# A change to a kernel

A Trainium2 kernel in raw Bass. Each change is traced through the code before it is run; then its result is given, and at the end why.

## The inputs

From the reference program:

~~~python
D_MODEL = 1024
BATCH = 1
SEQ = 512
DEPTH = 1
HEAD_DIM = 64
MIX_WIDTH = D_MODEL
ATTN_WIDTH = MIX_WIDTH // 2
FOURIER_WIDTH = MIX_WIDTH - ATTN_WIDTH
N_FOURIER_GROUPS = FOURIER_WIDTH // HEAD_DIM
N_Q_HEADS = ATTN_WIDTH // HEAD_DIM
Q_PER_KV = 4
N_KV_HEADS = N_Q_HEADS // Q_PER_KV
KV_WIDTH = N_KV_HEADS * HEAD_DIM
IN_PROJ_WIDTH = FOURIER_WIDTH + ATTN_WIDTH + 2 * KV_WIDTH
WINDOW = 128
BLOCK = 128
N_BUCKETS = 32
MAX_DISTANCE = 128
N_EXPERTS = 16
CAPACITY_FACTOR = 2
D_EXPERT = 1024
N_ADA = 6
EPS = 1e-6
DEPTH_2 = 2
BLOCK_Q = 128
NORM_EPS = 1e-6
MLA_HEADS = 8
MLA_Q_RANK = 256
MLA_KV_RANK = 128
MLA_NOPE = 64
MLA_ROPE = 32
MLA_V = 64
ROPE_BASE = 10000.0
DIFF_HEADS = 4
DIFF_QK = 64
DIFF_V = 2 * DIFF_QK
DIL_CONFIGS = ((128, 1), (512, 4), (2048, 16))
DIL_GROUPS = len(DIL_CONFIGS)
DIL_HEADS_PER_GROUP = 4
SB_HEADS = 4
D_FF = 2816
CONV_WIDTH = 3
EVEN_IN = sum(EVEN_SPLITS)
EVEN_OUT = MLA_HEADS * MLA_V + DIFF_HEADS * DIFF_V
SB_QKV = SB_HEADS * HEAD_DIM
def setup_inputs(seed=0):
    out = dict(first_inputs(seed))
    for name, value in second_inputs(seed + 1).items():
        if name != "x":
            out[name + "_2"] = value
    return out
def setup_inputs(seed=0):
    import zlib
    import numpy as np
    out = dict(_drawn_inputs(seed))
    spreads = {}
    factors = {'norm_mix_g': 8.0,
     'norm_ffn_g': 5.161,
     'b_fourier': 2.827,
     'q_norm_g': 8.0,
     'k_norm_g': 8.0,
     'sink': 8.0,
     'ev_cq_g_2': 6.716,
     'ev_ckv_g_2': 3.635,
     'ev_lam_k2_2': 34.176,
     'ffn_conv_b_2': 16.749,
     'ev_lam_q1_2': 8.0,
     'ev_lam_k1_2': 8.0,
     'ev_lam_q2_2': 5.296,
     'ev_subln_g_2': 8.0,
     'ev_post_g_2': 6.221,
     'od_pre_g_2': 5.303,
     'od_post_g_2': 6.708,
     'ffn_pre_g_2': 3.275,
     'ffn_post_g_2': 4.685}
    for name, (base, spread) in spreads.items():
        noise = np.random.default_rng([zlib.crc32(name.encode()), seed]).standard_normal(out[name].shape)
        drawn = base * np.exp(spread * noise) if base else spread * noise
        out[name] = __import__('jax').numpy.asarray(drawn.astype(out[name].dtype))
    for name, factor in factors.items():
        out[name] = (out[name] * factor).astype(out[name].dtype)
    return out
~~~

## The kernel

This version passes the check below. Parts that the changes do not touch are left out, as marked.

~~~python
import math
from contextlib import ExitStack
import numpy as np
import concourse.bass as bass
from concourse import mybir
F32 = mybir.dt.float32
ALU = mybir.AluOpType
ACT = mybir.ActivationFunctionType
AX_X = mybir.AxisListType.X
P = 128
S = 512
TT = S // P
D = 1024
DT = D // P
HD = 64
EPS = 1e-6
NEG = -1e30
N_HEADS, KV_HEADS = 8, 2
WIN = 128
N_BUCKETS, MAX_DIST = 32, 128
BIAS_W = 512
N_EXP, CAP, D_EXP = 16, 64, 1024
PAIRS = N_EXP // 2
MLA_H, NOPE, ROPE, VD = 8, 64, 32, 64
DIFF_H, DIFF_V = 4, 128
LAM_INIT = 0.8 - 0.6 * math.exp(-0.3 * 0)
DILS = ((128, 1), (512, 4), (2048, 16))
DIL_H = 4
SB_H = 4
D_FF = 2816
FT = D_FF // P
RING = 8
SLAB = 2048
ADA_C = 6 * D // SLAB
VEC_GROUPS = [
# ... lines 36 to 43 left out
def vec_columns():
    at = {}
    for g, group in enumerate(VEC_GROUPS):
        r = 0
        for name, n, off in group:
            at.setdefault(name, g * P + r - off)
            r += n
    return at
def slopes(n):
    return [float(np.float32(2.0 ** (-8.0 * i / n))) for i in range(1, n + 1)]
# ... lines 54 to 85 left out
    norm = 1 / math.sqrt(S * HD)
# ... lines 87 to 108 left out
def build(nc, t, out, CONST_AT, stop=99):
    VEC = vec_columns()
    with ExitStack() as ctx:
        def sb(name, shape):
            return ctx.enter_context(nc.sbuf_tensor(name, shape, F32))
        sems = {}
        def sem(name):
            if name not in sems:
                sems[name] = ctx.enter_context(nc.semaphore(name))
            return sems[name]
        ring = sb("ring", [P, RING, SLAB])
        xT = sb("xT", [P, DT, S])
        hT = sb("hT", [P, DT, S])
        const = sb("const", [P, t["const"].shape[1]])
        vec = sb("vec", [P, len(VEC_GROUPS) * P])
        mod = sb("mod", [P, 48])
        gain1, gain2 = sb("gain1", [P, DT]), sb("gain2", [P, DT])
        small = sb("small", [P, 96])
        SQ = 3
        square = sb("square", [P, SQ, S])
        root = sb("root", [P, TT])
        root_diag = sb("root_diag", [P, S])
        rstd = sb("rstd", [P, 2, S])
        normed = rstd
        WORK = 20000
        work = sb("work", [P, WORK])
        bank = [ctx.enter_context(nc.psum_tensor(f"bank{i}", [P, S], F32)) for i in range(8)]
        bias_dram = nc.dram_tensor("bias_rows", (N_HEADS, BIAS_W), F32, kind="Internal").ap()
        def cst(name):
            a, w = CONST_AT[name]
            return const[:, a:a + w]
        ident, ones, head_ones = cst("ident"), cst("ones"), cst("head_ones")
        rel, causal = cst("rel"), cst("causal")
        ymix = hT
        def col(name, i=0):
            return vec[:, VEC[name] + i:VEC[name] + i + 1]
        class Area:
            def __init__(self, at=0):
                self.at = at
            def take(self, *shape):
                n = int(np.prod(shape))
                v = work[:, self.at:self.at + n]
                self.at += n
                assert self.at <= WORK, self.at
                if len(shape) == 1:
                    return v
                names = "abcd"[:len(shape)]
                return v.rearrange(f"p ({' '.join(names)}) -> p {' '.join(names)}",
                                   **{x: s for x, s in zip(names, shape)})
        eps_col = small[:, 0:1]
# ... lines 159 to 170 left out
        x_tok = a.take(TT, D)
# ... lines 172 to 175 left out
        ADA_BANK = [0, 6, 7]
# ... lines 177 to 245 left out
        out_ff = a.take(DT, S)
# ... lines 247 to 250 left out
        def slab_view(g):
            return ring[:, g % RING, :]
        def plan(pieces, used, count):
            g = len(slabs)
            slabs.append((pieces, used, count))
            slot_count[g % RING] += 16 * len(pieces)
            loaded_at[g] = slot_count[g % RING]
            return g
        def plan_cols(w, c0, n, used, count):
            kt = w.shape[0] // P
            v = slab_view(len(slabs))[:, 0:kt * n].rearrange("p (k n) -> p k n", k=kt)
            g = plan([(v, w[:, c0:c0 + n].rearrange("(k p) n -> p k n", p=P))], used, count)
            return g, v
        def plan_rows(w, k0, nk, used, count):
            n = w.shape[1]
            v = slab_view(len(slabs))[:, 0:nk * n].rearrange("p (k n) -> p k n", k=nk)
            g = plan([(v, w[k0 * P:(k0 + nk) * P, :].rearrange("(k p) n -> p k n", p=P))], used, count)
            return g, v
        def loaded(eng, g):
            eng.wait_ge(slot_loaded[g % RING], loaded_at[g])
        w_ada = t["w_ada"][0]
        ada_w = []
        def plan_ada(c):
            for k in range(DT):
                v = slab_view(len(slabs))
                ada_w.append((plan([(v, w_ada[P * k:P * k + P, SLAB * c:SLAB * c + SLAB])], sem("ada_used"), len(ada_w) + 1), v))
# ... lines 277 to 305 left out
        E_SLABS = 12
        MOE_N = N_EXP * E_SLABS
        def moe_source(e, w):
            if w < 8:
                m = t["w_gate"] if w % 2 == 0 else t["w_up"]
                k0 = w // 2
            else:
                m = t["w_down"]
                k0 = w - 8
            return m[0, e][k0 * 2 * P:(k0 + 1) * 2 * P, :].rearrange("(k p) n -> p k n", p=P)
# ... lines 316 to 327 left out
        def plan_ffn(i):
            up, down = [], []
            wu, wd = t["ffn_w_up_2"][i], t["ffn_w_down_2"][i]
            for j in range(FT):
                v = slab_view(len(slabs)).rearrange("p (k b c) -> p k b c", k=DT, b=2)
                pieces = [(v[:, :, b, :], wu[:, D_FF * b + P * j:D_FF * b + P * j + P]
                           .rearrange("(k p) n -> p k n", p=P)) for b in range(2)]
                up.append((plan(pieces, sem(f"up{i}_done"), 2 * (j + 1)), v))
            for j in range(FT // 2):
                down.append(plan_rows(wd, 2 * j, 2, sem(f"down{i}_used"), j + 1))
            return up, down
# ... lines 339 to 346 left out
        def half(v, i, n=HD):
            return v[n * (i % 2):n * (i % 2) + n]
# ... lines 349 to 387 left out
        WIN_A = ("win", win_units, HD ** -0.5, s1, [pt1[:, i, :] for i in range(2)], [[0], [1]], [[2], [3]], [4, 5])
        MLA_A = ("mla", mla_units, (NOPE + ROPE) ** -0.5, s2, [pt2[:, i, :] for i in range(2)], [[0], [1]], [[2], [3]], [4, 5])
        DIFF_A = ("diff", diff_units, 64 ** -0.5, s2_diff, [pt2[:, i, :] for i in range(2)], [[0, 1], [2, 3]], [[4], [5]], [6, 7])
        DIL_A = ("dil", dil_units, HD ** -0.5, s3, pt3, [[0, 1, 2]], [[3, 4, 5]], [6, 7])
# ... lines 392 to 395 left out
        def att_end(name, what):
            n = {a[0]: len(a[1]) for a in (WIN_A, MLA_A, DIFF_A, DIL_A)}[name]
            return sem(f"att_{what}"), FIRST_UNIT[name] + n
# ... lines 399 to 471 left out
            def seen(value):
                dve.wait_ge(sem("dve_link"), value)
# ... lines 474 to 514 left out
                        first_there = mark(dve.tensor_scalar(p0, p0, st_rec[:, v % 2, 0:1], None, ALU.mult))
                        seen(max(neg_there, first_there))
                        o = dve.scalar_tensor_tensor(p0, s[:, v % s.shape[1], S:S + w], st_rec[:, v % 2, 1:2], p0, ALU.mult, ALU.add)
                    else:
                        o = dve.tensor_scalar(p0, p0, st_rec[:, v % 2, 0:1], None, ALU.mult)
                    o.then_inc(sem("att_probs"), 1)
        NORMS = [("mix", 8, 1, 8, 0), ("qk", 5, 5, 5, 0), ("ffn", 8, 1, 8, 0), ("evpre", 8, 1, 8, 0), ("c", 3, 2, 2, 0),
                 ("sub", 4, 4, 4, 0), ("evpost", 8, 1, 0, 8), ("fpre0", 8, 1, 8, 0), ("fpost0", 8, 1, 0, 8),
                 ("odpre", 8, 1, 8, 0), ("odpost", 8, 1, 0, 8), ("fpre1", 8, 1, 8, 0), ("fpost1", 8, 1, 0, 8)]
        BEFORE = {x[0]: tuple(sum(y[c] for y in NORMS[:i]) for c in range(1, 5)) for i, x in enumerate(NORMS)}
        WIDE = [x[0] for x in NORMS if x[0] not in ("qk", "c", "sub")]
        def scaled(name, n=1):
            return sem("norm_scaled"), BEFORE[name][2] + n
        def added(name, k=DT):
            return sem("x_added"), BEFORE[name][3] + k
        def rms_act(act, name, norms):
            s0, n0, _, _ = BEFORE[name]
            i = 0
            for n, (srcs, _, inv) in enumerate(norms):
                for x in srcs:
                    if i >= SQ:
                        act.wait_ge(sem("norm_summed"), s0 + i - SQ + 1)
                    act.activation(square[:, i % SQ, :], x, ACT.Square).then_inc(sem("norm_squared"), 1)
                    i += 1
                act.wait_ge(sem("norm_summed"), s0 + i)
                if n >= 2:
                    act.wait_ge(*scaled(name, n - 1))
                act.activation(rstd[:, n % 2, :], bank[6 + n % 2][:, :], ACT.Sqrt, scale=inv, bias=eps_col)\
                   .then_inc(sem("norm_root"), 1)
        def rms_pe(pe, name, norms):
            s0, n0, _, _ = BEFORE[name]
            i = 0
            for n, (srcs, m, _) in enumerate(norms):
                if n >= 2:
                    pe.wait_ge(sem("norm_root"), n0 + n - 1)
                for j in range(len(srcs)):
                    pe.wait_ge(sem("norm_squared"), s0 + i + 1)
                    pe.matmul(bank[6 + n % 2][:, :], m, square[:, i % SQ, :], start=(j == 0), stop=(j == len(srcs) - 1))\
                      .then_inc(sem("norm_summed"), 1)
                    i += 1
        def rms_dve(dve, name, n, scale_tiles):
            n0 = BEFORE[name][1]
            dve.wait_ge(sem("norm_root"), n0 + n + 1)
            dve.reciprocal(rstd[:, n % 2, :], rstd[:, n % 2, :]).then_inc(sem("norm_inverse"), 1)
            dve.wait_ge(sem("norm_inverse"), n0 + n + 1)
            for o, x, g in scale_tiles:
                e = dve.scalar_tensor_tensor(o, x, g, rstd[:, n % 2, :], ALU.mult, ALU.mult)
            e.then_inc(sem("norm_scaled"), 1)
        def wide_square(act, name, k, x):
            s0 = BEFORE[name][0]
            if k >= SQ:
                act.wait_ge(sem("norm_summed"), s0 + k - SQ + 1)
            act.activation(square[:, k % SQ, :], x, ACT.Square).then_inc(sem("norm_squared"), 1)
        def wide_root(act, name):
            s0, n0, _, _ = BEFORE[name]
            act.wait_ge(sem("norm_summed"), s0 + DT)
            act.activation(root[:, :], bank[6][:, 0:TT], ACT.Sqrt, scale=1.0 / D, bias=eps_col)\
               .then_inc(sem("norm_root"), 1)
        def wide_sum(pe, name, k):
            s0 = BEFORE[name][0]
            pe.wait_ge(sem("norm_squared"), s0 + k + 1)
            for i in range(TT):
                mm = pe.matmul(bank[6][:, i:i + 1], square[:, k % SQ, P * i:P * i + P], ones[:, 0:1],
                               start=(k == 0 and i == 0), stop=(k == DT - 1), skip_group_check=True)
            mm.then_inc(sem("norm_summed"), 1)
        def wide_spread(pe, name):
            n = WIDE.index(name)
            pe.wait_ge(sem("norm_diag"), n + 1)
            pe.matmul(bank[7][:, :], ones, root_diag[:, :], start=True, stop=True).then_inc(sem("norm_spread"), 1)
        def wide_diag(dve, name):
            n, n0 = WIDE.index(name), BEFORE[name][1]
            dve.wait_ge(sem("norm_root"), n0 + 1)
            dve.reciprocal(root[:, :], root[:, :]).then_inc(sem("norm_inverse"), 1)
            dve.wait_ge(sem("norm_inverse"), n0 + 1)
            for i in range(TT):
                e = dve.tensor_scalar(root_diag[:, P * i:P * i + P], ident, root[:, i:i + 1], None, ALU.mult)
            e.then_inc(sem("norm_diag"), 1)
            dve.wait_ge(sem("norm_spread"), n + 1)
        def wide_scale(dve, name, gain):
            wide_diag(dve, name)
            for k in range(DT):
                dve.scalar_tensor_tensor(hT[:, k, :], xT[:, k, :], gain(k), bank[7][:, :], ALU.mult, ALU.mult)\
                   .then_inc(sem("norm_scaled"), 1)
        def add_normed_dve(dve, name, src, gain):
            wide_diag(dve, name)
            t0 = BEFORE[name][3]
            for k in range(DT):
                if k >= 2:
                    dve.wait_ge(*added(name, k - 1))
                dve.scalar_tensor_tensor(normed[:, k % 2, :], src[:, k, :], gain(k), bank[7][:, :], ALU.mult, ALU.mult)\
                   .then_inc(sem("norm_tile"), 1)
                dve.wait_ge(sem("norm_tile"), t0 + k + 1)
                dve.tensor_tensor(xT[:, k, :], xT[:, k, :], normed[:, k % 2, :], ALU.add).then_inc(sem("x_added"), 1)
        def norm_x_act(act, name, ready):
            for k in range(DT):
                act.wait_ge(*ready(k))
                wide_square(act, name, k, xT[:, k, :])
            wide_root(act, name)
        def norm_x_pe(pe, name):
            for k in range(DT):
                wide_sum(pe, name, k)
            wide_spread(pe, name)
        def out_norm_act(act, step, name, o):
            for k in range(DT):
                copy_out(act, step, k, 4, o[:, k, :], P, S)
                act.wait_ge(sem(f"{step}_copied"), k + 1)
                wide_square(act, name, k, o[:, k, :])
            wide_root(act, name)
        q1_tiles = [q1[:, i, :] for i in range(4)]
        NORM_QK = [([x], head_ones, 1.0 / HD) for x in q1_tiles + [k1]]
        NORM_C = [([cq[:, 0, :], cq[:, 1, :]], ones, 1.0 / 256), ([ckv], ones, 1.0 / 128)]
        NORM_SUB = [([ymix[:, 4 + h, :]], ones, 1.0 / DIFF_V) for h in range(DIFF_H)]
        def project_pe(pe, name, banks, tiles, ready=None, norm=None):
            for i, (g, st, mv, m, w) in enumerate(tiles):
                loaded(pe, g)
                if i >= len(banks):
                    pe.wait_ge(sem(f"{name}_copied"), i - len(banks) + 1)
                for kt in range(len(st)):
                    if ready and i == 0:
                        pe.wait_ge(*ready(kt))
                    mm = pe.matmul(bank[banks[i % len(banks)]][0:m, 0:w], st[kt], mv[kt], start=(kt == 0),
                                   stop=(kt == len(st) - 1))
                mm.then_inc(sem(f"{name}_done"), 1)
                if norm and i >= 1:
                    wide_sum(pe, norm, i - 1)
            if norm:
                wide_sum(pe, norm, len(tiles) - 1)
                wide_spread(pe, norm)
        def features(gv, src, c0, n=P):
            g, v = gv
            kt = v.shape[1]
            return (g, [v[:, k, c0:c0 + n] for k in range(kt)], [src[:, k, :] for k in range(kt)], n, S)
        def tokens(gv, src, i, c0, n):
            g, v = gv
            kt = v.shape[1]
            return (g, [src[:, k, P * i:P * i + P] for k in range(kt)], [v[:, k, c0:c0 + n] for k in range(kt)], P, n)
        def copy_out(eng, name, i, nb, o, m, w, scale=1.0):
            eng.wait_ge(sem(f"{name}_done"), i + 1)
            src = bank[i % nb][0:m, 0:w]
            eng.activation(o, src, ACT.Copy, scale=scale).then_inc(sem(f"{name}_copied"), 1)
        in1_tiles = ([tokens(in_u[j], hT, i, 0, 256) for j in range(2) for i in range(TT)]
                     + [(g, [v[:, k, r, :] for k in range(DT)], [hT[:, k, :] for k in range(DT)], P, S)
# ... lines 657 to 674 left out
        SB_COL = [0, 512, 896, 1152]
        def sb_part(v, kt):
            return v[:, SB_COL[kt]:SB_COL[kt] + S - P * kt]
        block = ctx.enter_context(nc.Block())
        def sb_scores_pe(pe, h):
            if h:
                pe.wait_ge(sem("sb_keep"), h)
            for kt in range(TT):
                w = S - P * kt
                pe.matmul(bank[kt][:, 0:w], half(sk3, h)[:, h // 2, P * kt:P * kt + P],
                          half(sq3, h)[:, h // 2, P * kt:S], start=True, stop=True).then_inc(sem("sb_scores"), 1)
        def sb_after_pe(pe, h):
            pe.wait_ge(sem("sb_keep"), h + 1)
            for kt in reversed(range(TT)):
                if kt == 0 and h:
                    pe.wait_ge(sem("sb_out"), h)
                w = S - P * kt
                lk = sb_lk[h % 2]
                mm = pe.matmul(bank[4 + kt][:, 0:w], cst("later_keys"), sb_part(lk, kt), start=True, stop=(kt == TT - 1))
                for k2 in range(kt + 1, TT):
                    mm = pe.matmul(bank[4 + kt][:, P * (k2 - kt):w], ones, sb_part(lk, k2), start=False, stop=(k2 == TT - 1))
                mm.then_inc(sem("sb_after"), 1)
        def sb_values_pe(pe, h):
            pe.wait_ge(sem("sb_weights"), h + 1)
            for kt in range(TT):
                mm = pe.matmul(bank[4][0:HD, P * kt:S], sv3[:, kt, HD * h:HD * h + HD], sb_part(sb_a[h % 2], kt),
                               start=(kt == 0), stop=(kt == TT - 1))
            mm.then_inc(sem("sb_pv"), 1)
        def sb_log_act(act, h):
            t = sb_t[h % 2]
            if h >= 2:
                act.wait_ge(sem("sb_keep"), h - 1)
            for kt in range(TT):
                act.wait_ge(sem("sb_scores"), TT * h + kt + 1)
                act.activation(sb_part(t, kt), bank[kt][:, 0:S - P * kt], ACT.Abs).then_inc(sem("sb_abs"), 1)
            act.wait_ge(sem("sb_abs"), TT * h + TT)
            act.activation(t, t, ACT.Exp, scale=-1.0).then_inc(sem("sb_small"), 1)
            act.wait_ge(sem("sb_small"), h + 1)
            act.activation(t, t, ACT.Ln, bias=1.0).then_inc(sem("sb_log"), 1)
        def sb_exp_act(act, h):
            act.wait_ge(sem("sb_sum"), h + 1)
            act.activation(sb_a[h % 2], sb_a[h % 2], ACT.Exp).then_inc(sem("sb_exp"), 1)
        def sb_out_act(act, h):
            act.wait_ge(sem("sb_pv"), h + 1)
            act.activation(half(ymix, h)[:, 2 + h // 2, :], bank[4][0:HD, :], ACT.Copy).then_inc(sem("sb_out"), 1)
# ... lines 720 to 734 left out
        def sb_sum_dve(dve, h):
            if h >= 2:
                dve.wait_ge(sem("sb_pv"), h - 1)
            for kt in reversed(range(TT)):
                dve.wait_ge(sem("sb_after"), TT * h + TT - kt)
                o = dve.tensor_tensor(sb_part(sb_a[h % 2], kt), bank[4 + kt][:, 0:S - P * kt], sb_part(sb_lb[h % 2], kt), ALU.add)
            o.then_inc(sem("sb_sum"), 1)
        def sb_weights_dve(dve, h):
            dve.wait_ge(sem("sb_exp"), h + 1)
            for kt in range(TT):
                d = sb_part(sb_a[h % 2], kt)[:, 0:P]
                o = dve.tensor_tensor(d, d, cst("strict"), ALU.mult)
            o.then_inc(sem("sb_weights"), 1)
        @block.sync
        def _(sp):
            sp.dma_start(x_tok, t["x"][0].rearrange("(i p) d -> p i d", p=P)).then_inc(sem("x_loaded"), 16)
            sp.dma_start(const[:, :], t["const"]).then_inc(sem("const_loaded"), 16)
            def load(g):
                pieces, _, _ = slabs[g]
                if g >= RING:
                    _, used, count = slabs[g - RING]
                    sp.wait_ge(used, count)
                for o, i in pieces:
                    sp.dma_start(o, i).then_inc(slot_loaded[g % RING], 16)
            sp.wait_ge(sem("vec_loaded"), 16 * sum(len(g) for g in VEC_GROUPS))
            for g in range(RING):
                load(g)
            for g in range(RING, MOE_0):
                load(g)
            if stop >= 6:
                def moe_load(e, w, m):
                    slot = (MOE_0 + m) % RING
                    sp.dma_start(ring[:, slot, :].rearrange("p (k n) -> p k n", k=2), moe_source(e, w))\
                      .then_inc(slot_loaded[slot], 16)
                for m in range(RING):
                    _, used, count = slabs[MOE_0 - RING + m]
                    sp.wait_ge(used, count)
                    moe_load(0, m, m)
                with sp.Fori(0, PAIRS - 1) as i:
                    for s in range(2 * E_SLABS):
                        sp.wait_ge(sem("moe_used"), i * (2 * E_SLABS) + (s + 1))
                        moe_load(i * 2 + (RING + s) // E_SLABS, (RING + s) % E_SLABS, RING + s)
                for s in range(2 * E_SLABS - RING):
                    m = MOE_N - 2 * E_SLABS + RING + s
                    sp.wait_ge(sem("moe_used"), m - RING + 1)
                    moe_load(m // E_SLABS, m % E_SLABS, m)
            if stop >= 7:
                for g in range(MOE_0 + MOE_N, len(slabs)):
                    if stop < 8 and g > ev_out[-1][0]: break
                    if stop < 9 and g > ffn_w[0][1][-1][0]: break
                    if stop < 10 and g > od_out[-1][0]: break
                    load(g)
            sp.wait_ge(sem("y_copied"), 2 * TT)
            sp.dma_start(out[0].rearrange("(i p) d -> p i d", p=P), x_tok).then_inc(sem("y_stored"), 16)
            sp.wait_ge(sem("y_stored"), 16)
        @block.gpsimd
        def _(pool):
            for o, name in ((qg_col, "q_norm_g"), (kg_col, "k_norm_g")):
                for b in range(2):
                    pool.dma_start(o[HD * b:HD * b + HD], t[name].rearrange("a n -> n a")).then_inc(sem("gain_loaded"), 16)
            pool.dma_start(subln_g, t["ev_subln_g_2"].rearrange("a n -> n a")).then_inc(sem("gain_loaded"), 16)
            pool.dma_start(sink_b, t["sink"].to_broadcast([P, N_HEADS])).then_inc(sem("gain_loaded"), 16)
            for i, name in enumerate(("ev_lam_q1_2", "ev_lam_k1_2", "ev_lam_q2_2", "ev_lam_k2_2")):
                pool.dma_start(lam_b[:, i, :], t[name].to_broadcast([P, HD])).then_inc(sem("lam_loaded"), 16)
            if stop >= 2:
                pool.wait_ge(sem("x_turned"), DT)
                pool.wait_ge(sem("lam_used"), 1)
                pool.wait_ge(sem("vec_turned"), len(VEC_GROUPS))
                pool.memset(chan_w, 0.0).then_inc(sem("chan_zero"), 1)
                pool.wait_ge(sem("chan_zero"), 1)
                pool.memset(relb[N_BUCKETS:N_BUCKETS + 1], 1.0).then_inc(sem("mask_row"), 1)
                pool.dma_start(wf[0:HD].rearrange("c (g d) -> c g d", g=8), t["w_fourier"][0].rearrange("g c d -> c g d"))\
                    .then_inc(sem("wf_loaded"), 16)
                pool.dma_start(relb[0:N_BUCKETS], t["rel_bias"]).then_inc(sem("relb_loaded"), 16)
                pool.wait_ge(sem("four_done"), TT)
                pool.wait_ge(sem("mask_row"), 1)
                pool.memset(mod_row[:, 1:ADA_C, :], 0.0).then_inc(sem("rest_zero"), 1)
            if stop >= 5:
                pool.wait_ge(sem("out1_done"), DT)
                pool.dma_start(w_rt, t["w_router"][0].rearrange("(k p) e -> p k e", p=P)).then_inc(sem("router_loaded"), 16)
        @block.tensor
        def _(pe):
            pe.wait_ge(sem("const_loaded"), 16)
            pe.wait_ge(sem("vec_loaded"), 16 * sum(len(g) for g in VEC_GROUPS))
            for g, group in enumerate(VEC_GROUPS):
                n = sum(x[1] for x in group)
                if g >= 2:
                    pe.wait_ge(sem("vec_copied"), g - 1)
                pe.transpose(bank[g % 2][:, 0:n], vec_row[0:n, g, :], ident[0:n, 0:n]).then_inc(sem("vec_turned"), 1)
            pe.wait_ge(sem("x_loaded"), 16)
            for k in range(DT):
# ... lines 826 to 833 left out
            def ada_slab(m):
                loaded(pe, ada_w[m][0])
                s = m % DT
                for j in range(TT):
                    mm = pe.matmul(bank[ADA_BANK[m // DT]][32 * j:32 * j + 1, :], silu_c[:, s:s + 1],
                                   ada_w[m][1][:, S * j:S * j + S], start=(s == 0), stop=(s == DT - 1))
                mm.then_inc(sem("ada_used"), 1)
            def ada_turn(c):
                pe.wait_ge(sem("ada_row"), c + 1)
                for q in range(TT):
                    mm = pe.transpose(bank[ADA_BANK[c]][:, P * q:P * q + 97], mod_row[0:97, c, P * q:P * q + P],
                                      ident[0:97, 0:97])
                mm.then_inc(sem("ada_turned"), 1)
            for m in range(DT):
                ada_slab(m)
            ada_turn(0)
            wide_spread(pe, "mix")
            project_pe(pe, "in1", [0, 1, 2, 3], in1_tiles, ready=lambda k: (sem("h1_ready"), k + 1))
            if stop >= 2:
                rms_pe(pe, "qk", NORM_QK)
                pe.wait_ge(sem("wf_loaded"), 16)
                pe.wait_ge(sem("in1_copied"), len(in1_tiles))
                cd = cst("chan_dft")
# ... lines 857 to 926 left out
                def moe_loaded(i, m):
                    slot = (MOE_0 + m) % RING
                    pe.wait_ge(slot_loaded[slot], i * (16 * 2 * E_SLABS // RING) + (moe_base[slot] + 16 * (m // RING + 1)))
                    return ring[:, slot, :].rearrange("p (k n) -> p k n", k=2)
# ... lines 931 to 970 left out
                            pe.wait_ge(sem("scattered"), i * DT + (k - 1))
                        pe.matmul(bank[(7, 2)[k % 2]][:, :], y_e[:, P * k:P * k + P], g_T, start=True, stop=True)\
                          .then_inc(sem("scatter_done"), 1)
                    pe.wait_ge(sem("scattered"), i * DT + DT)
# ... lines 975 to 1010 left out
            def ffn_pe(i):
                norm_x_pe(pe, f"fpre{i}")
                up, down = ffn_w[i]
                for j, (g, v) in enumerate(up):
                    loaded(pe, g)
                    for b in range(2):
                        if j >= 3:
                            pe.wait_ge(sem(f"up{i}_conv"), 2 * (j - 3) + b + 1)
                        for k in range(DT):
                            if j == 0 and b == 0:
                                pe.wait_ge(*scaled(f"fpre{i}", k + 1))
                            mm = pe.matmul(bank[2 * (j % 3) + b][:, :], v[:, k, b, :], hT[:, k, :], start=(k == 0), stop=(k == DT - 1))
                        mm.then_inc(sem(f"up{i}_done"), 1)
                pe.wait_ge(sem(f"up{i}_conv"), 2 * FT)
                for j, (g, v) in enumerate(down):
                    loaded(pe, g)
                    pe.wait_ge(sem(f"up{i}_act"), 2 * j + 2)
                    for k2 in range(2):
                        k = 2 * j + k2
                        for m in range(DT):
                            mm = pe.matmul(bank[m][:, :], v[:, k2, P * m:P * m + P], ff[:, k, :], start=(k == 0), stop=(k == FT - 1))
                    mm.then_inc(sem(f"down{i}_used"), 1)
                pe.wait_ge(sem(f"down{i}_copied"), DT)
                norm_x_pe(pe, f"fpost{i}")
            if stop >= 8:
                ffn_pe(0)
            if stop >= 9:
                norm_x_pe(pe, "odpre")
                project_pe(pe, "odin", [0, 1, 2, 3], odin_tiles, ready=lambda k: scaled("odpre", k + 1))
# ... lines 1040 to 1052 left out
                pe.wait_ge(sem("sb_out"), SB_H)
                project_pe(pe, "out3", [0, 1, 2, 3],
                           [features(gv, ymix, P * c) for gv in od_out for c in range(4)],
                           norm="odpost")
            if stop >= 10:
                ffn_pe(1)
            pe.wait_ge(sem("x_final"), 1)
            for i in range(TT):
                for j in range(2):
                    n = 2 * i + j
                    if n >= 4:
                        pe.wait_ge(sem("y_copied"), n - 3)
                    for k in range(4):
                        mm = pe.transpose(bank[n % 4][:, P * k:P * k + P], xT[:, 4 * j + k, P * i:P * i + P], ident)
                    mm.then_inc(sem("y_turned"), 1)
        @block.scalar
        def _(act):
            flat = {n: t[n] for n in VEC}
            for g, group in enumerate(VEC_GROUPS):
                r = 0
                for name, n, off in group:
# ... lines 1074 to 1078 left out
            for g, group in enumerate(VEC_GROUPS):
                n = sum(x[1] for x in group)
                act.wait_ge(sem("vec_turned"), g + 1)
                act.activation(vec[:, P * g:P * g + n], bank[g % 2][:, 0:n], ACT.Copy).then_inc(sem("vec_copied"), 1)
            act.wait_ge(sem("vec_copied"), len(VEC_GROUPS))
            act.activation(silu_c, vec[:, VEC["c"]:VEC["c"] + DT], ACT.Silu).then_inc(sem("silu_c"), 1)
            for k in range(DT):
                act.wait_ge(sem("x_turned"), k + 1)
                act.activation(xT[:, k, :], bank[2 + k % 4][:, :], ACT.Copy).then_inc(sem("x_copied"), 1)
            act.wait_ge(sem("lam_dots"), 1)
            act.activation(lam_t[:, 2:4], lam_t[:, 0:2], ACT.Exp).then_inc(sem("lam_exp"), 1)
            act.wait_ge(sem("eps_set"), 1)
            norm_x_act(act, "mix", lambda k: (sem("x_copied"), k + 1))
            def ada_rows(c):
                act.wait_ge(sem("rest_zero" if c else "rows_zero"), 1)
                act.wait_ge(sem("ada_used"), DT * (c + 1))
                for j in range(TT):
                    r = act.activation(mod_row[32 * j:32 * j + 1, c, :], bank[ADA_BANK[c]][32 * j:32 * j + 1, :], ACT.Copy)
                r.then_inc(sem("ada_row"), 1)
# ... lines 1098 to 1167 left out
            if stop >= 7:
# ... lines 1169 to 1173 left out
                for h in range(MLA_H):
                    act.wait_ge(sem("mlaq_done"), 2 * h + 1)
                    act.activation(q_mla[0:96, h, :], bank[h % 2][0:96, :], ACT.Copy).then_inc(sem("mlaq_copied"), 1)
                for h in range(MLA_H):
                    act.wait_ge(sem("mlak_done"), h + 1)
                    act.activation(k_mla[0:NOPE, h, :], bank[h % 4][0:NOPE, :], ACT.Copy).then_inc(sem("mlak_copied"), 1)
                for i in range(TT):
                    act.wait_ge(sem("mlak_done"), MLA_H + i + 1)
                    act.activation(v_mla[:, i, :], bank[(MLA_H + i) % 4][:, :], ACT.Copy).then_inc(sem("mlak_copied"), 1)
                attention_act(act, MLA_A)
                attention_act(act, DIFF_A)
# ... lines 1185 to 1187 left out
            def ffn_act(i):
                norm_x_act(act, f"fpre{i}", lambda k: added(("evpost", "odpost")[i], k + 1))
                cb, cw = VEC["ffn_conv_b_2"] + 44 * i, VEC["ffn_conv_w_2"] + 132 * i
                for j in range(FT):
                    for b in range(2):
                        f = FT * b + j
                        n = 2 * j + b
                        act.wait_ge(sem(f"up{i}_done"), n + 1)
                        if j >= 2:
                            act.wait_ge(sem(f"up{i}_act"), j - 1)
                        act.activation(conv[:, j % 2, b, :], bank[2 * (j % 3) + b][:, :], ACT.Identity,
                                       scale=vec[:, cw + 88 + f:cw + 89 + f], bias=vec[:, cb + f:cb + f + 1])\
                           .then_inc(sem(f"up{i}_tap"), 1)
                    act.wait_ge(sem(f"up{i}_conv"), 2 * j + 1)
                    act.activation(conv[:, j % 2, 0, :], conv[:, j % 2, 0, :], ACT.Silu).then_inc(sem(f"up{i}_silu"), 1)
                for m in range(DT):
                    act.wait_ge(sem(f"down{i}_used"), FT // 2)
                    act.activation(out_ff[:, m, :], bank[m][:, :], ACT.Copy).then_inc(sem(f"down{i}_copied"), 1)
                for m in range(DT):
                    act.wait_ge(sem(f"down{i}_copied"), m + 1)
                    wide_square(act, f"fpost{i}", m, out_ff[:, m, :])
                wide_root(act, f"fpost{i}")
            if stop >= 8:
                ffn_act(0)
            if stop >= 9:
                norm_x_act(act, "odpre", lambda k: added("fpost0", k + 1))
                sq_at = len(odin_out) - TT - 4
# ... lines 1215 to 1223 left out
                    if h + 2 < SB_H:
                        sb_log_act(act, h + 2)
                    sb_out_act(act, h)
                out_norm_act(act, "out3", "odpost", out_odd)
            if stop >= 10:
                ffn_act(1)
            for n in range(2 * TT):
                act.wait_ge(sem("y_turned"), n + 1)
                act.activation(x_tok[:, n // 2, S * (n % 2):S * (n % 2) + S], bank[n % 4][:, :], ACT.Copy)\
                   .then_inc(sem("y_copied"), 1)
        @block.vector
        def _(dve):
            links = [0]
            def mark(ins):
                links[0] += 1
                ins.then_inc(sem("dve_link"), 1)
                return links[0]
            def link(ins):
                dve.wait_ge(sem("dve_link"), mark(ins))
            dve.memset(eps_col, EPS).then_inc(sem("eps_set"), 1)
            dve.memset(mod_row[:, 0, :], 0.0).then_inc(sem("rows_zero"), 1)
            dve.wait_ge(sem("lam_loaded"), 64)
# ... lines 1246 to 1248 left out
            link(dve.tensor_tensor(lam_t[:, 4:5], lam_t[:, 3:4], lam_t[:, 2:3], ALU.subtract))
            dve.tensor_scalar(neg_lam, lam_t[:, 4:5], -LAM_INIT, None, ALU.add).then_inc(sem("lam_used"), 1)
            dve.wait_ge(sem("gain_loaded"), 96)
            link(dve.tensor_scalar(subln_g, subln_g, 1.0 - LAM_INIT, None, ALU.mult))
            mod_v = mod[:, :].rearrange("p (c j q) -> p c j q", c=ADA_C, j=TT)
            b_v = vec[:, VEC["b_ada"]:VEC["b_ada"] + 48].rearrange("p (c j q) -> p c j q", c=ADA_C, j=TT)
            def ada_columns(c):
                dve.wait_ge(sem("ada_turned"), c + 1)
                turned = bank[ADA_BANK[c]][:, :].rearrange("p (q j r) -> p j q r", q=TT, j=TT)[:, :, :, 0]
                link(dve.tensor_tensor(mod_v[:, c], turned, b_v[:, c], ALU.add))
            def ada_gain(o, scale, g):
                link(dve.scalar_tensor_tensor(o[:, :], mod[:, scale:scale + DT], 1.0, vec[:, VEC[g]:VEC[g] + DT], ALU.add, ALU.mult))
            ada_columns(0)
# ... lines 1262 to 1275 left out
                                             ALU.add).then_inc(sem("out1_copied"), 1)
# ... lines 1277 to 1321 left out
                                                 ALU.mult, ALU.add).then_inc(sem("scattered"), 1)
                    dve.wait_ge(sem("scattered"), i * DT + DT)
            if stop >= 7:
# ... lines 1325 to 1327 left out
                R = slice(NOPE, NOPE + ROPE)
# ... lines 1329 to 1342 left out
                def diff_bias(u):
                    if u % TT == 0:
                        link(dve.scalar_tensor_tensor(dbias, rel, slopes(DIFF_H)[u // TT], causal, ALU.mult, ALU.add))
# ... lines 1346 to 1353 left out
            def ffn_dve(i):
                wide_scale(dve, f"fpre{i}", lambda k: col("ffn_pre_g_2", DT * i + k))
                cw = VEC["ffn_conv_w_2"] + 132 * i
                for j in range(FT):
                    for b in range(2):
                        f = FT * b + j
                        n = 2 * j + b
                        y, u = conv[:, j % 2, b, :], bank[2 * (j % 3) + b]
                        dve.wait_ge(sem(f"up{i}_tap"), n + 1)
                        link(dve.scalar_tensor_tensor(y[:, 1:S], u[:, 0:S - 1], vec[:, cw + 44 + f:cw + 45 + f], y[:, 1:S],
                                                      ALU.mult, ALU.add))
                        dve.scalar_tensor_tensor(y[:, 2:S], u[:, 0:S - 2], vec[:, cw + f:cw + f + 1], y[:, 2:S],
                                                 ALU.mult, ALU.add).then_inc(sem(f"up{i}_conv"), 1)
                    dve.wait_ge(sem(f"up{i}_silu"), j + 1)
                    dve.wait_ge(sem(f"up{i}_conv"), 2 * j + 2)
                    dve.tensor_tensor(ff[:, j, :], conv[:, j % 2, 0, :], conv[:, j % 2, 1, :], ALU.mult)\
                       .then_inc(sem(f"up{i}_act"), 1)
                add_normed_dve(dve, f"fpost{i}", out_ff, lambda k: col("ffn_post_g_2", DT * i + k))
            if stop >= 8:
                dve.wait_ge(*added("evpost"))
                ffn_dve(0)
            if stop >= 9:
                dve.wait_ge(*added("fpost0"))
                wide_scale(dve, "odpre", lambda k: col("od_pre_g_2", k))
                dsl = slopes(3 * DIL_H)
                def dil_bias(u):
                    if u % TT == 0:
                        h = u // TT
                        for g in range(3):
                            hd = g * DIL_H + h
                            link(dve.scalar_tensor_tensor(bias3[:, g, :], rel, dsl[hd], cst(f"dil{g}"), ALU.mult, ALU.add))
# ... lines 1385 to 1391 left out
                    if h + 2 < SB_H:
                        sb_keep_dve(dve, link, h + 2)
                add_normed_dve(dve, "odpost", out_odd, lambda k: col("od_post_g_2", k))
            if stop >= 10:
                dve.wait_ge(*added("odpost"))
                ffn_dve(1)
            dve.wait_ge(*{99: added("fpost1"), 9: added("odpost"), 8: added("fpost0"), 7: added("evpost"),
                          6: (sem("scattered"), DT * PAIRS), 4: (sem("out1_copied"), DT)}[stop])
            dve.memset(small[:, 95:96], 0.0).then_inc(sem("x_final"), 1)
_INS = ["x", "c", "rel_bias", "w_ada", "b_ada", "norm_mix_g", "norm_ffn_g", "w_in", "w_fourier", "b_fourier", "q_norm_g",
        "k_norm_g", "sink", "w_out", "w_router", "w_gate", "w_up", "w_down", "ev_pre_g_2", "ev_w_in_2", "ev_cq_g_2",
        "ev_w_uq_2", "ev_ckv_g_2", "ev_w_ukv_2", "ev_lam_q1_2", "ev_lam_k1_2", "ev_lam_q2_2", "ev_lam_k2_2",
        "ev_subln_g_2", "ev_w_out_2", "ev_post_g_2", "od_pre_g_2", "od_w_in_2", "od_w_out_2", "od_post_g_2",
        "ffn_pre_g_2", "ffn_w_up_2", "ffn_conv_w_2", "ffn_conv_b_2", "ffn_w_down_2", "ffn_post_g_2"]
def kernel(**inputs):
# ... lines 1407 to 1412 left out
    t = {n: nc.dram_tensor(f"in_{n}", a.shape, mybir.dt.from_np(a.dtype), kind="ExternalInput").ap()
         for n, a in arrays.items()}
    out = nc.dram_tensor("out", (1, S, D), F32, kind="ExternalOutput").ap()
# ... lines 1416 to 1419 left out
~~~

## The check

Each version is built for the chip and then run in the instruction-level simulator with its race detector on. The run must end, and the outputs must be finite and agree with the reference within bounds. A version can fail by a data race, a semaphore race, a deadlock, NaN or inf, wrong values, a read of memory that it has not written, or a refusal by the build. The simulator fills memory that was never written with NaN and refuses most reads of bytes that still belong to an earlier tile.

## Change 1, to the kernel above

~~~diff
--- before.py
+++ after.py
@@ -126,8 +126,7 @@
         small = sb("small", [P, 96])
         SQ = 3
         square = sb("square", [P, SQ, S])
-        root = sb("root", [P, TT])
-        root_diag = sb("root_diag", [P, S])
+        root = sb("root", [P, S])
         rstd = sb("rstd", [P, 2, S])
         normed = rstd
         WORK = 20000
@@ -518,6 +517,7 @@
                     else:
                         o = dve.tensor_scalar(p0, p0, st_rec[:, v % 2, 0:1], None, ALU.mult)
                     o.then_inc(sem("att_probs"), 1)
+        DOWN_ORDER = [6, 0, 1, 2, 3, 4, 5, 7]
         NORMS = [("mix", 8, 1, 8, 0), ("qk", 5, 5, 5, 0), ("ffn", 8, 1, 8, 0), ("evpre", 8, 1, 8, 0), ("c", 3, 2, 2, 0),
                  ("sub", 4, 4, 4, 0), ("evpost", 8, 1, 0, 8), ("fpre0", 8, 1, 8, 0), ("fpost0", 8, 1, 0, 8),
                  ("odpre", 8, 1, 8, 0), ("odpost", 8, 1, 0, 8), ("fpre1", 8, 1, 8, 0), ("fpost1", 8, 1, 0, 8)]
@@ -568,43 +568,36 @@
         def wide_root(act, name):
             s0, n0, _, _ = BEFORE[name]
             act.wait_ge(sem("norm_summed"), s0 + DT)
-            act.activation(root[:, :], bank[6][:, 0:TT], ACT.Sqrt, scale=1.0 / D, bias=eps_col)\
+            act.activation(root[:, :], bank[6][:, :], ACT.Sqrt, scale=1.0 / D, bias=eps_col)\
                .then_inc(sem("norm_root"), 1)
         def wide_sum(pe, name, k):
             s0 = BEFORE[name][0]
             pe.wait_ge(sem("norm_squared"), s0 + k + 1)
-            for i in range(TT):
-                mm = pe.matmul(bank[6][:, i:i + 1], square[:, k % SQ, P * i:P * i + P], ones[:, 0:1],
-                               start=(k == 0 and i == 0), stop=(k == DT - 1), skip_group_check=True)
-            mm.then_inc(sem("norm_summed"), 1)
-        def wide_spread(pe, name):
-            n = WIDE.index(name)
-            pe.wait_ge(sem("norm_diag"), n + 1)
-            pe.matmul(bank[7][:, :], ones, root_diag[:, :], start=True, stop=True).then_inc(sem("norm_spread"), 1)
-        def wide_diag(dve, name):
-            n, n0 = WIDE.index(name), BEFORE[name][1]
+            pe.matmul(bank[6][:, :], ones, square[:, k % SQ, :], start=(k == 0), stop=(k == DT - 1))\
+              .then_inc(sem("norm_summed"), 1)
+        def wide_inverse(dve, name):
+            n0 = BEFORE[name][1]
             dve.wait_ge(sem("norm_root"), n0 + 1)
             dve.reciprocal(root[:, :], root[:, :]).then_inc(sem("norm_inverse"), 1)
             dve.wait_ge(sem("norm_inverse"), n0 + 1)
-            for i in range(TT):
-                e = dve.tensor_scalar(root_diag[:, P * i:P * i + P], ident, root[:, i:i + 1], None, ALU.mult)
-            e.then_inc(sem("norm_diag"), 1)
-            dve.wait_ge(sem("norm_spread"), n + 1)
         def wide_scale(dve, name, gain):
-            wide_diag(dve, name)
+            wide_inverse(dve, name)
             for k in range(DT):
-                dve.scalar_tensor_tensor(hT[:, k, :], xT[:, k, :], gain(k), bank[7][:, :], ALU.mult, ALU.mult)\
+                dve.scalar_tensor_tensor(hT[:, k, :], xT[:, k, :], gain(k), root[:, :], ALU.mult, ALU.mult)\
                    .then_inc(sem("norm_scaled"), 1)
         def add_normed_dve(dve, name, src, gain):
-            wide_diag(dve, name)
+            wide_inverse(dve, name)
             t0 = BEFORE[name][3]
-            for k in range(DT):
-                if k >= 2:
-                    dve.wait_ge(*added(name, k - 1))
-                dve.scalar_tensor_tensor(normed[:, k % 2, :], src[:, k, :], gain(k), bank[7][:, :], ALU.mult, ALU.mult)\
-                   .then_inc(sem("norm_tile"), 1)
-                dve.wait_ge(sem("norm_tile"), t0 + k + 1)
-                dve.tensor_tensor(xT[:, k, :], xT[:, k, :], normed[:, k % 2, :], ALU.add).then_inc(sem("x_added"), 1)
+            for k in range(DT + 1):
+                if k < DT:
+                    if k >= 2:
+                        dve.wait_ge(*added(name, k - 1))
+                    dve.scalar_tensor_tensor(normed[:, k % 2, :], src[:, k, :], gain(k), root[:, :], ALU.mult, ALU.mult)\
+                       .then_inc(sem("norm_tile"), 1)
+                if k >= 1:
+                    dve.wait_ge(sem("norm_tile"), t0 + k)
+                    dve.tensor_tensor(xT[:, k - 1, :], xT[:, k - 1, :], normed[:, (k - 1) % 2, :], ALU.add)\
+                       .then_inc(sem("x_added"), 1)
         def norm_x_act(act, name, ready):
             for k in range(DT):
                 act.wait_ge(*ready(k))
@@ -613,7 +606,6 @@
         def norm_x_pe(pe, name):
             for k in range(DT):
                 wide_sum(pe, name, k)
-            wide_spread(pe, name)
         def out_norm_act(act, step, name, o):
             for k in range(DT):
                 copy_out(act, step, k, 4, o[:, k, :], P, S)
@@ -639,7 +631,6 @@
                     wide_sum(pe, norm, i - 1)
             if norm:
                 wide_sum(pe, norm, len(tiles) - 1)
-                wide_spread(pe, norm)
         def features(gv, src, c0, n=P):
             g, v = gv
             kt = v.shape[1]
@@ -784,9 +775,11 @@
                     if stop < 9 and g > ffn_w[0][1][-1][0]: break
                     if stop < 10 and g > od_out[-1][0]: break
                     load(g)
-            sp.wait_ge(sem("y_copied"), 2 * TT)
-            sp.dma_start(out[0].rearrange("(i p) d -> p i d", p=P), x_tok).then_inc(sem("y_stored"), 16)
-            sp.wait_ge(sem("y_stored"), 16)
+            for j in range(2):
+                sp.wait_ge(sem("y_copied"), 4 * (j + 1))
+                sp.dma_start(out[0][:, S * j:S * j + S].rearrange("(i p) d -> p i d", p=P), x_tok[:, :, S * j:S * j + S])\
+                  .then_inc(sem("y_stored"), 16)
+            sp.wait_ge(sem("y_stored"), 32)
         @block.gpsimd
         def _(pool):
             for o, name in ((qg_col, "q_norm_g"), (kg_col, "k_norm_g")):
@@ -847,7 +840,6 @@
             for m in range(DT):
                 ada_slab(m)
             ada_turn(0)
-            wide_spread(pe, "mix")
             project_pe(pe, "in1", [0, 1, 2, 3], in1_tiles, ready=lambda k: (sem("h1_ready"), k + 1))
             if stop >= 2:
                 rms_pe(pe, "qk", NORM_QK)
@@ -1030,7 +1022,7 @@
                         for m in range(DT):
                             mm = pe.matmul(bank[m][:, :], v[:, k2, P * m:P * m + P], ff[:, k, :], start=(k == 0), stop=(k == FT - 1))
                     mm.then_inc(sem(f"down{i}_used"), 1)
-                pe.wait_ge(sem(f"down{i}_copied"), DT)
+                pe.wait_ge(sem(f"down{i}_copied"), 1)
                 norm_x_pe(pe, f"fpost{i}")
             if stop >= 8:
                 ffn_pe(0)
@@ -1056,15 +1048,13 @@
                            norm="odpost")
             if stop >= 10:
                 ffn_pe(1)
-            pe.wait_ge(sem("x_final"), 1)
-            for i in range(TT):
-                for j in range(2):
-                    n = 2 * i + j
-                    if n >= 4:
-                        pe.wait_ge(sem("y_copied"), n - 3)
-                    for k in range(4):
-                        mm = pe.transpose(bank[n % 4][:, P * k:P * k + P], xT[:, 4 * j + k, P * i:P * i + P], ident)
-                    mm.then_inc(sem("y_turned"), 1)
+            for k in range(DT):
+                pe.wait_ge(*added("fpost1", k + 1))
+                if k >= 4:
+                    pe.wait_ge(sem("y_copied"), k - 3)
+                for i in range(TT):
+                    mm = pe.transpose(bank[k % 4][:, P * i:P * i + P], xT[:, k, P * i:P * i + P], ident)
+                mm.then_inc(sem("y_turned"), 1)
         @block.scalar
         def _(act):
             flat = {n: t[n] for n in VEC}
@@ -1200,12 +1190,9 @@
                            .then_inc(sem(f"up{i}_tap"), 1)
                     act.wait_ge(sem(f"up{i}_conv"), 2 * j + 1)
                     act.activation(conv[:, j % 2, 0, :], conv[:, j % 2, 0, :], ACT.Silu).then_inc(sem(f"up{i}_silu"), 1)
-                for m in range(DT):
-                    act.wait_ge(sem(f"down{i}_used"), FT // 2)
-                    act.activation(out_ff[:, m, :], bank[m][:, :], ACT.Copy).then_inc(sem(f"down{i}_copied"), 1)
-                for m in range(DT):
-                    act.wait_ge(sem(f"down{i}_copied"), m + 1)
-                    wide_square(act, f"fpost{i}", m, out_ff[:, m, :])
+                act.wait_ge(sem(f"down{i}_used"), FT // 2)
+                for n, m in enumerate(DOWN_ORDER):
+                    wide_square(act, f"fpost{i}", n, bank[m][:, :])
                 wide_root(act, f"fpost{i}")
             if stop >= 8:
                 ffn_act(0)
@@ -1227,9 +1214,9 @@
                 out_norm_act(act, "out3", "odpost", out_odd)
             if stop >= 10:
                 ffn_act(1)
-            for n in range(2 * TT):
-                act.wait_ge(sem("y_turned"), n + 1)
-                act.activation(x_tok[:, n // 2, S * (n % 2):S * (n % 2) + S], bank[n % 4][:, :], ACT.Copy)\
+            for k in range(DT):
+                act.wait_ge(sem("y_turned"), k + 1)
+                act.activation(x_tok[:, :, P * k:P * k + P], bank[k % 4][:, :].rearrange("p (i d) -> p i d", i=TT), ACT.Copy)\
                    .then_inc(sem("y_copied"), 1)
         @block.vector
         def _(dve):
@@ -1368,6 +1355,10 @@
                     dve.wait_ge(sem(f"up{i}_conv"), 2 * j + 2)
                     dve.tensor_tensor(ff[:, j, :], conv[:, j % 2, 0, :], conv[:, j % 2, 1, :], ALU.mult)\
                        .then_inc(sem(f"up{i}_act"), 1)
+                dve.wait_ge(sem(f"down{i}_used"), FT // 2)
+                for m in DOWN_ORDER:
+                    dve.tensor_scalar(out_ff[:, m, :], bank[m][:, :], 1.0, None, ALU.mult).then_inc(sem(f"down{i}_copied"), 1)
+                dve.wait_ge(sem(f"down{i}_copied"), DT)
                 add_normed_dve(dve, f"fpost{i}", out_ff, lambda k: col("ffn_post_g_2", DT * i + k))
             if stop >= 8:
                 dve.wait_ge(*added("evpost"))
@@ -1395,9 +1386,6 @@
             if stop >= 10:
                 dve.wait_ge(*added("odpost"))
                 ffn_dve(1)
-            dve.wait_ge(*{99: added("fpost1"), 9: added("odpost"), 8: added("fpost0"), 7: added("evpost"),
-                          6: (sem("scattered"), DT * PAIRS), 4: (sem("out1_copied"), DT)}[stop])
-            dve.memset(small[:, 95:96], 0.0).then_inc(sem("x_final"), 1)
 _INS = ["x", "c", "rel_bias", "w_ada", "b_ada", "norm_mix_g", "norm_ffn_g", "w_in", "w_fourier", "b_fourier", "q_norm_g",
         "k_norm_g", "sink", "w_out", "w_router", "w_gate", "w_up", "w_down", "ev_pre_g_2", "ev_w_in_2", "ev_cq_g_2",
         "ev_w_uq_2", "ev_ckv_g_2", "ev_w_ukv_2", "ev_lam_q1_2", "ev_lam_k1_2", "ev_lam_q2_2", "ev_lam_k2_2",
~~~

### Trace

1. Hunks in order.
- Allocation: `root` grows from [P, 4] to [P, 512]; `root_diag` [P, 512] goes.
- `DOWN_ORDER = [6, 0, 1, 2, 3, 4, 5, 7]` is new.
- `wide_root` reads all of `bank[6]`; `wide_sum` becomes one matmul `ones`ᵀ·`square`; `wide_spread` goes; `wide_diag` becomes `wide_inverse` (no `norm_diag`, no `norm_spread`).
- `wide_scale` and `add_normed_dve` read `root` in place of `bank[7]`; the add is shifted one trip (`norm_tile`, `x_added`).
- Calls of `wide_spread` leave `norm_x_pe`, `project_pe` and the "mix" section.
- SP: the store becomes two DMAs, `y_copied` 4 and 8, `y_stored` 32.
- `ffn_pe`: waits `down{i}_copied` 1, not 8.
- PE tail: transposes per feature tile `k` into `bank[k % 4]`, waiting on `x_added`.
- `ffn_act`: the copies go; ScalarE squares `bank[m]` directly.
- ScalarE tail: copies into `x_tok[:, :, P*k:P*k+P]`.
- `ffn_dve`: VectorE copies `bank[m]` to `out_ff` and increments `down{i}_copied`.
- `x_final` goes.

2. Space. SBUF changes by +2048 − 16 − 2048 bytes a partition, a net of −16.

3. New `wide_sum`. With `ones` as the stationary operand, every partition of `bank[6]` gets the sum over partitions of `square[:, k % 3, :]`, 512 fp32 columns, one bank. `start=(k == 0)` opens the group and k = 1..7 accumulate. The result is the per-token sum on all partitions, so `root` after Sqrt and reciprocal equals what `bank[7]` held. `norm_summed` still rises by 8 per norm, matching `NORMS`.

4. Removed names. Do unprinted lines still call `wide_diag` or `wide_spread`? The lines for "mix" and "ffn" on VectorE (1262 to 1275, 1277 to 1321) are left out and the diff does not touch them; nothing is concluded from them.

5. Overwrite of `root`. VectorE now reads `root` through all eight scale instructions, so the next `wide_root` must follow them. fpre0 to fpost0: `wide_root` follows `down0_used` 11, which follows `up0_act`, issued after `dve.wait_ge(up0_tap)`; `up0_tap` follows `up0_done` 1, and that matmul group waited `scaled("fpre0", k + 1)` up to 8. fpost0 to odpre: `norm_x_act` waits `added("fpost0", 8)`, whose add waited `norm_tile` t0+8, the last read of `root`. Both close on those waits.

6. Removed `norm_spread` wait and `bank[6]`. `wide_spread` made PE wait for `norm_diag`, hence for ScalarE's read of `bank[6]`. In `ffn_pe`, the first later write is behind `scaled(fpre, 1)`, which follows `norm_inverse` and `norm_root`. For "mix", `ada_slab` writes `ADA_BANK[1] = 6` later; printed before it is `project_pe("in1")`, waiting on `h1_ready`, whose increment is left out.

7. `add_normed_dve`, with t0 the base. k=0 writes `normed[0]` (`norm_tile` t0+1). k=1 writes `normed[1]`, waits t0+1, adds tile 0 (`x_added` 1). k=2 waits `added(name, 1)`, rewrites `normed[0]`, waits t0+2, adds tile 1. k=5 waits added 4 (the add of tile 3, reader of `normed[1]`), then adds tile 4. k=8 waits t0+8 and adds tile 7. Eight tiles and eight adds result; each reuse waits on its reader.

8. `down{i}_used`. FT = 22, so `down` has 11 slabs and the count ends at 11 = `FT // 2`. The increment sits on the last matmul; the Trainium skill, "TensorE: Matmul & The Clock Gate", states that matmuls finish in program order, so 11 covers all eight banks.

9. PE's overwrite of `bank[6]` in fpost. `wide_sum` k=0 writes `bank[6]` with `start=True`. VectorE's copy of bank 6 is first in `DOWN_ORDER` and gives `down{i}_copied` 1, which PE waits on. ScalarE's Square of bank 6 is n=0 and gives `norm_squared` s0+1, which `wide_sum` waits on. Both readers are done before the write, and no other bank is written in this norm now that `wide_spread` is gone.

10. The two readers against each other. ScalarE runs `act.wait_ge(sem(f"down{i}_used"), FT // 2)` and then `wide_square(act, f"fpost{i}", n, bank[m][:, :])`. VectorE runs `dve.wait_ge(sem(f"down{i}_used"), FT // 2)` and then `dve.tensor_scalar(out_ff[:, m, :], bank[m][:, :], ...)`. Both walk `DOWN_ORDER` and both cover 128 partitions. Does any semaphore separate them?
- n=0, bank 6: ScalarE has no wait inside `wide_square` (k < 3). VectorE has none. The same increment, value 11, releases both.
- n=1, bank 0 and n=2, bank 1: again no wait on either side.
- n=3, bank 2: ScalarE waits `norm_summed` s0+1, which follows `down{i}_copied` 1. That orders it after VectorE's read of bank 6 only, not bank 2.
- n=7, bank 7: ScalarE waits `norm_summed` s0+5; this chain still carries only `down{i}_copied` 1.
The line `act.wait_ge(sem(f"down{i}_copied"), m + 1)` was removed, and VectorE waits on no `norm_squared` before its copies. The Trainium skill, "PSUM — Partial Sum Buffer", states that two engines on one bank and quadrant at once raise a collision error, a ScalarE read with a VectorE read included, and that colliding readers mostly get wrong data. All eight banks have such an unordered pair, first bank 6 in `ffn 0`.

11. `out_ff` on VectorE. `dve.wait_ge(sem(f"down{i}_copied"), DT)` stands before `add_normed_dve` reads it. The copy has one PSUM input and an SBUF output, which is legal. It follows `down{i}_used` 11, as the old copy did.

12. Tail on PE. k=0 waits `added("fpost1", 1)` and writes `bank[0]`. Its earlier readers: VectorE's copies are covered by `down1_copied` 8 before the adds; ScalarE's squares are covered through `norm_summed`, `norm_root` and `norm_inverse`. k=4 waits `y_copied` 1 before reusing bank 0; k=7 waits 4 for bank 3. Column block i of the bank holds tokens of tile i by features of tile k.

13. Tail on ScalarE and SP. Source `p i d` [128, 4, 128] matches `x_tok[:, :, 128k:128k+128]`. `x_tok` is now written while adds still run: at k=0 only one add is known done, and `out_ff` tiles 2..7 may still be read. Do `x_tok` and `out_ff` overlap in `work`? The `Area` offsets (159 to 170, 177 to 245) are left out, so this stays open. Store j=0 waits `y_copied` 4 for columns 0:512, j=1 waits 8 for 512:1024. Two DMAs share `y_stored`, and the only wait is for the full 32.

14. Weighing. Step 10 is the fault that the printed lines establish: ScalarE and VectorE read the same PSUM banks with no ordering edge, on every schedule, and start on bank 6 from one increment. It is met in `ffn 0`, before the possible `x_tok` overlap of step 13, which comes at the end and depends on unprinted offsets. The counts in steps 3, 7, 8 and 12 agree, so no deadlock is expected. The forecast is a data race in the form of a PSUM bank conflict between the Square and the `tensor_scalar` on `bank[6]`.

Verdict before the run: it fails with a data race (chance of passing: 14 in 100).

### Result

The version failed with a data race.

~~~text
PsumBankConflict: PSUM bank conflict (core 0): Activation READ(bank6) and the earlier DVE READ(bank6) both use PSUM bank 6, partitions 0-31, and nothing orders them: the earlier instruction is DVE instruction #858 and engine Activation is only synchronized with DVE instructions through #857.
Prior Instruction I-8418 : DVE TensorScalarPtr wait:S[down0_used]>=11 out=[dt.float32@work_set+16384:[[20000, 128], [1, 512]]] in=[dt.float32@bank6_set:[[512, 128], [1, 512]], 1] op0=AluOpType.mult reverse0=False op1=AluOpType.bypass reverse1=False apply_transpose=False is_tensor_scalar_addr=False is_scalar_tensor_tensor=False is_tensor_tensor_scan=False negate_second_output=False  update:S[down0_copied]++1
Current Instruction I-6241 : ACT Activation wait:S[down0_used]>=11 out=[dt.float32@square_set:[[1536, 128], [1, 512]]] in=[dt.float32@bank6_set:[[512, 128], [1, 512]], 0, 1, 0] func=ActivationFunctionType.Square  update:S[norm_squared]++1
~~~

## Trying a fix

Step 10 found it: I-6241, ScalarE's Square, and DVE #858, I-8418, both read `bank6` on `down0_used` 11, with Activation synchronized only through #857. A repair must order each bank's two reads; VectorE's existing `down{i}_copied` increments, in the same `DOWN_ORDER`, supply that in both FFNs.

~~~diff
--- before.py
+++ after.py
@@ -1193,4 +1193,5 @@
                 act.wait_ge(sem(f"down{i}_used"), FT // 2)
                 for n, m in enumerate(DOWN_ORDER):
+                    act.wait_ge(sem(f"down{i}_copied"), n + 1)
                     wide_square(act, f"fpost{i}", n, bank[m][:, :])
                 wide_root(act, f"fpost{i}")
~~~

Count n + 1 means VectorE has read `bank[DOWN_ORDER[n]]` before ScalarE squares it, for all eight banks in both FFNs. VectorE's copies wait only on `down{i}_used`, so no cycle arises, and no count or space total changes. The remaining risk is hidden: the earlier `x_tok` writes of the tail may overlap `out_ff`, whose offsets rest on left-out lines. That overlap seems unlikely, so a pass is expected. Chance of passing: 86 in 100.

The patched version passed the check.

The run confirms the order of the two reads in both feed-forward blocks; the patched version was not run on a chip. This is a cure: each Square follows VectorE's copy of its own bank, and reads of different banks may still overlap. Given up is the freedom of Square n to start before copy n. ScalarE's wait for `down{i}_used` is now redundant. The forecast's doubt about `x_tok` and `out_ff` was a guess at left-out lines; the check reported no race there.

## Why change 1 failed

The deciding rule is in the Trainium skill, "PSUM — Partial Sum Buffer": two engines may not access one bank and quadrant at once, two reads included. That page reports a collision error on trn2 and mostly wrong data for colliding readers, so a run on a chip would go wrong when the reads overlap (not run). Before the change ScalarE alone read the down matmuls' results from these banks, and it squared `out_ff` from SBUF.

The trace in hindsight. The trace's forecast was right, and step 10 decided it: it named both readers, their shared release and the first bank.

Steps 4, 6 (the "mix" part) and 13 rested on left-out lines and were left open. The patched version differs only in the wait before each Square and keeps the code those steps doubted, so the check found no missing name, no conflict on `bank[6]` in "mix" and no race between `x_tok` and `out_ff`. The unordered pairs on the other seven banks are not in the message; the per-bank wait orders them as well.

To carry over. When a change lets a second engine access a PSUM bank and quadrant that another engine also accesses, be it only to read, check that something orders the two accesses; a common wait on the producing matmul orders neither reader against the other.
